# A change to a kernel

A Trainium2 kernel in raw Bass. Each change is traced through the code before it is run; then its result is given, and at the end why.

## The inputs

From the reference program:

~~~python
D_MODEL = 1024
BATCH = 1
SEQ = 256
DEPTH = 2
DEC_BATCH = 8
DEC_SEQ = 8
PAST_LEN = 2048
PAGE_SIZE = 128
GLA_HEADS = 4
GLA_DK = 64
GLA_DV = 128
GLA_RANK = 16
GLA_TAU = 16.0
GLA_CHUNK = 64
SB_HEADS = 4
SB_DIM = 64
SB_BLOCK = 128
SB_BIAS_INIT = -8.0
CONV_CH = 256
CONV_WIDTH = 31
D_FF = 2816
EPS = 1e-6
GLA_QK = GLA_HEADS * GLA_DK
GLA_V = GLA_HEADS * GLA_DV
SB_W = SB_HEADS * SB_DIM
MIX_WIDTH = GLA_V + SB_W + CONV_CH
IN_SIZES = (GLA_QK, GLA_QK, GLA_V, GLA_V, GLA_RANK, SB_W, SB_W, SB_W, 2 * CONV_CH)
IN_COLS = sum(IN_SIZES)
kernel_name = "hymba_gla_stickbreak_conformer_macaron_step"
_drawn_inputs = setup_inputs
def setup_inputs(seed: int = 0) -> dict:
    key = jax.random.key(seed)
    keys = jax.random.split(key, 32)
    f32 = jnp.float32
    nrm = lambda i, shape, scale: jax.random.normal(keys[i], shape, f32) * scale
    gain = lambda i, shape: 1.0 + 0.02 * jax.random.normal(keys[i], shape, f32)
    n_pages = PAST_LEN // PAGE_SIZE
    n_used = DEC_BATCH * n_pages
    n_pool = n_used + (n_used + 3) // 4
    page_table = jax.random.permutation(keys[4], n_pool)[:n_used].reshape(DEC_BATCH, n_pages).astype(jnp.int32)
    L, D, F = DEPTH, D_MODEL, D_FF
    return {
        'x_prompt': nrm(0, (BATCH, SEQ, D), 1.0),
        'x_sample': nrm(1, (DEC_BATCH, DEC_SEQ, D), 1.0),
        'cache_sb_k': nrm(2, (L, n_pool, PAGE_SIZE, SB_HEADS, SB_DIM), 1.0),
        'cache_sb_v': nrm(3, (L, n_pool, PAGE_SIZE, SB_HEADS, SB_DIM), 1.0),
        'page_table': page_table,
        'state_gla': nrm(5, (L, DEC_BATCH, GLA_HEADS, GLA_DK, GLA_DV), 1.0),
        'state_conv': nrm(6, (L, DEC_BATCH, CONV_WIDTH - 1, CONV_CH), 0.5),
        'ffn1_norm_pre': gain(7, (L, D)),
        'ffn1_norm_post': gain(8, (L, D)),
        'ffn1_w_gate': nrm(9, (L, D, F), D ** -0.5),
        'ffn1_w_up': nrm(10, (L, D, F), D ** -0.5),
        'ffn1_w_down': nrm(11, (L, F, D), F ** -0.5),
        'mix_norm_pre': gain(12, (L, D)),
        'mix_norm_post': gain(13, (L, D)),
        'w_in': nrm(14, (L, D, IN_COLS), D ** -0.5),
        'gla_w_a2': nrm(15, (L, GLA_RANK, GLA_QK), GLA_RANK ** -0.5),
        'gla_b_a': nrm(16, (L, GLA_QK), 0.1),
        'gla_norm': gain(17, (L, GLA_V)),
        'sb_bias': SB_BIAS_INIT + nrm(28, (L, SB_HEADS), 0.1),
        'conv_w': nrm(18, (L, CONV_WIDTH, CONV_CH), CONV_WIDTH ** -0.5),
        'conv_b': nrm(19, (L, CONV_CH), 0.02),
        'conv_norm_g': gain(20, (L, CONV_CH)),
        'conv_norm_b': nrm(21, (L, CONV_CH), 0.02),
        'w_out': nrm(22, (L, MIX_WIDTH, D), MIX_WIDTH ** -0.5),
        'ffn2_norm_pre': gain(23, (L, D)),
        'ffn2_norm_post': gain(24, (L, D)),
        'ffn2_w_gate': nrm(25, (L, D, F), D ** -0.5),
        'ffn2_w_up': nrm(26, (L, D, F), D ** -0.5),
        'ffn2_w_down': nrm(27, (L, F, D), F ** -0.5),
    }
def setup_inputs(seed=0):
    import zlib
    import numpy as np
    out = dict(_drawn_inputs(seed))
    spreads = {}
    factors = {'ffn1_norm_post': 2.881,
     'gla_norm': 14.361,
     'sb_bias': 8.0,
     'conv_norm_g': 16.857,
     'conv_norm_b': 16.859,
     'ffn2_norm_pre': 3.912,
     'ffn2_norm_post': 16.243,
     'mix_norm_post': 3.111}
    for name, (base, spread) in spreads.items():
        noise = np.random.default_rng([zlib.crc32(name.encode()), seed]).standard_normal(out[name].shape)
        drawn = base * np.exp(spread * noise) if base else spread * noise
        out[name] = __import__('jax').numpy.asarray(drawn.astype(out[name].dtype))
    for name, factor in factors.items():
        out[name] = (out[name] * factor).astype(out[name].dtype)
    return out
~~~

## The kernel

This version passes the check below. Parts that the changes do not touch are left out, as marked.

~~~python
from contextlib import ExitStack
import numpy as np
import concourse.bass as bass
from concourse import mybir
ALU = mybir.AluOpType
ACT = mybir.ActivationFunctionType
F32 = mybir.dt.float32
F32R = mybir.dt.float32r
U8 = mybir.dt.uint8
I32 = mybir.dt.int32
P = 128
D = 1024
# ... lines 13 to 17 left out
DB, DT = 8, 8
TS = DB * DT
T = TP + TS
NT = 3
G = 4
PAGES = 16
# ... lines 24 to 58 left out
    parts, at, n = [], {}, 0
# ... lines 60 to 63 left out
        at[name] = (n, n + a.shape[1])
# ... lines 65 to 96 left out
cso_turned cso_placed loga_pre loga_x loga_neg loga_l b_ready qk_d qk_e qk_ready qk_used att_done rect_done gates_ready khat_d khat_e khat_ready
# ... lines 98 to 100 left out
zn_prod zn_neg zn_l zn_lw wn_ready wn_turned wn_placed
# ... lines 102 to 104 left out
def per_layer():
    n = dict(state_loaded=64, state_out=80, st_out=32, conv_out=48, cst_turned=1, cst_placed=4, rs_placed=2, cleared=9, zin_act=6,
             zin_dve=NIN - 6, glu_ready=2, loga_pre=1, loga_x=2, loga_neg=1, loga_l=1, b_ready=2, qk_d=7, qk_e=7, qk_ready=7, qk_used=12,
# ... lines 108 to 110 left out
             pz_neg=3, pz_l=3, pz_sp=3, pz_cum=1, pz_lw=3, pz_w=3, po_prod=1, po_done=1, zn_prod=1, zn_neg=1, zn_l=1, zn_lw=1,
             wn_ready=1, wn_turned=1, wn_placed=1, sk_turned=1, sk_placed=2, cso_turned=1, cso_placed=2, v_turned=6, v_placed=18,
             kz_loaded=256, ks_loaded0=448, ks_loaded1=448, kp_loaded0=448, kp_loaded1=448, vs_loaded00=256, vs_loaded01=256, vs_loaded10=256, vs_loaded11=256, vp_loaded00=256, vp_loaded01=256, vp_loaded10=256, vp_loaded11=256,
             kt_turned=64, kt_copied=64, kt_used=16, z_placed=ITS, z_l=ITS, lw_ready=ITS, w_ready=ITS, wt_turned=ITS,
             wt_placed=ITS, v_used=2 * ITS, oq_placed=2, oq_turned=2, so_done=8, mix_hi=8, mix_lo=8)
# ... lines 116 to 139 left out
TURNS = {7: (0,), 8: (1,), 9: (2,), 10: (3, 4), 11: (5,), 12: (6, 7), 13: (8,), 14: (9,), 15: (10,), 16: (11,), 17: (12,), 18: (13,),
         19: (14,), 20: (15,), 21: (16,), 22: (17,)}
KEYS_EARLY = ((0,), (0, 1))
SLOT_OF = {h: m for m, hs in TURNS.items() for h in hs}
WEIGHTS_AT = {14: (2, 3), 16: (1, 4), 18: (0, 5), 20: (6,)}
MEAN_BANK = (3, 5, 0, 1)
class Steps:
# ... lines 147 to 154 left out
    def settle(self):
        self.eng.wait_ge(*self.last)
# ... lines 157 to 162 left out
def build(nc, ins, outs):
# ... lines 164 to 219 left out
    zn = sb("zn", [P, DB // G, TS], at=a)
# ... lines 221 to 229 left out
    dd = sb("dd", [P, 2, 2, T], at=a)
# ... lines 231 to 245 left out
    wT = sb("wT", [P, ITS, 4, P], at=[a[0]])
    yt = sb("yt", [P, NT, D], at=[a[0]])
    z_ = sb("z_", [P, ITS, 512], at=a)
# ... lines 249 to 278 left out
    sm = {name: stack.enter_context(nc.semaphore(name)) for name in SEMAPHORES.split()}
# ... lines 280 to 289 left out
    with nc.Block() as block:
        @block.sync
        def _(sp_):
# ... lines 293 to 316 left out
            for l in range(L):
                U = l * U_END
                def at(name, n):
                    return sm[name], l * per[name] + n
# ... lines 321 to 357 left out
                for m in range(7, 20):
                    load_in(m + 3)
                    for h in range(4, 2 * ITS):
                        if SLOT_OF[h - 2] == m:
                            keys(h)
                for it in range(ITS):
# ... lines 364 to 366 left out
                sp_.wait_ge(*at("v_used", 2 * ITS - 2))
# ... lines 368 to 379 left out
        def _(pool):
# ... lines 381 to 388 left out
            for l in range(L):
                U = l * U_END
                def at(name, n):
                    return sm[name], l * per[name] + n
# ... lines 393 to 449 left out
                for h in range(2, 2 * ITS):
# ... lines 451 to 462 left out
                for it in range(ITS):
# ... lines 464 to 473 left out
        def _(pe):
# ... lines 475 to 646 left out
            for l in range(L):
# ... lines 648 to 650 left out
                def at(name, n):
                    return sm[name], l * per[name] + n
# ... lines 653 to 755 left out
                def new_weights():
                    pe.wait_ge(*at("wn_ready", 1))
                    for g in range(DB // G):
                        last = pe.transpose(bank[6][0:TS, g * P:(g + 1) * P], zn[:, g, :], cst_("ident"))
# ... lines 760 to 785 left out
                def turn_khat():
                    pe.wait_ge(*at("khat_ready", 2))
                    pe.wait_ge(*at("rect_done", 6))
                    pe.wait_ge(*at("z_placed", ITS))
# ... lines 790 to 832 left out
                for m in range(4, NIN):
# ... lines 834 to 843 left out
                    h, last_h = TURNS[m][0], TURNS[m][-1]
                    if h < 2 * ITS:
# ... lines 846 to 870 left out
                    if last_h < 2 * ITS:
# ... lines 872 to 1034 left out
        def _(act):
            A = Steps(act, sm["act_step"])
# ... lines 1037 to 1046 left out
            def rsqrt(mean, out, tmp, done):
                A(nsa(tmp, mean, ACT.Ln, bias=cst_("eps")))
                A.settle()
                return A(nsa(out, tmp, ACT.Exp, scale=-0.5), done)
# ... lines 1051 to 1127 left out
                exp_ln()
                for n in range(KD):
                    for m in range(3):
                        if 3 * n + m + LEAD < 3 * KD + 5:
                            hi(Ud + 3 * n + m + LEAD)
                    evac_f(M, n, Ud + 3 * n + 2, bank[n % 4 if k2 < 2 * L - 1 else n % 2])
                if k2 < 2 * L - 1:
                    post_norm(M)
            exp_ln()
            for l in range(L):
                U = l * U_END
                M1 = 3 * l + 1
                def at(name, n):
                    return sm[name], l * per[name] + n
                def par(name, c):
                    return par_all[:, l, PAR[name] + c:PAR[name] + c + 1]
                ffn(2 * l, 3 * l, U)
                entry(M1, U + U_IN, bank[7])
                def place_state():
                    act.wait_ge(*at("cst_turned", 1))
                    act.wait_ge(*at("cleared", 2))
                    for g in range(2):
                        for c in range(2):
                            dst = ext[:, c, HALO + TP:].rearrange("p (b t) -> p b t", b=DB)[:, 4 * g:4 * g + 4, 0:HALO]
                            A(nsa(dst, bank[7][:, (2 * g + c) * 120:(2 * g + c + 1) * 120].rearrange("p (b t) -> p b t", b=4), ACT.Copy), sm["cst_placed"])
                    A(nsa(rsT[:, 0:2], bank[7][:, 480:482], ACT.Copy), sm["rs_placed"])
                    A(nsa(rsT[0:TS, 2:3], bank[7][0:TS, 482:483], ACT.Copy), sm["rs_placed"])
                def place_queries():
                    act.wait_ge(*at("cleared", 3))
                    act.wait_ge(*at("zin_dve", 2))
                    for h2 in range(2):
                        r = slice(h2 * DK, (h2 + 1) * DK)
                        for p_ in range(2):
                            dst = qb[r, p_, :].rearrange("p (b h q) -> p b h q", h=H, q=DT)[:, :, 2 * p_ + h2, :]
                            A(nsa(dst, qs[r, p_, TP:T].rearrange("p (b q) -> p b q", q=DT), ACT.Copy), sm["qb_ready"])
                def place_values(k_):
                    dst, c0 = (svn, k_ * P) if k_ < 2 else (gv, (k_ - 2) * P)
                    act.wait_ge(*at("v_turned", k_ + 1))
                    if k_ == 0:
                        act.wait_ge(*at("cleared", 9))
                    for n in range(NT):
                        rows = P if n < 2 else TS
                        A(nsa(dst[0:rows, n, c0:c0 + P], bank[5][0:rows, n * P:(n + 1) * P], ACT.Copy, scale=rsT[0:rows, n:n + 1]), sm["v_placed"])
                def decays(n_):
                    act.wait_ge(*at("qk_d", n_))
                    d = dd[:, n_ % 2, :, 0:T if n_ <= 3 else TP]
                    A(nsa(d, d, ACT.Abs))
                    A.settle()
                    A(nsa(d, d, ACT.Exp, scale=-1.0 / 16), sm["qk_e"])
                def place_rects(n_):
                    w = LEVELS[n_ - 1]
                    act.wait_ge(*at("qk_used", level_parts(n_)))
                    for h2 in range(2):
                        for c0 in range(0, P, 2 * w):
                            A(nsa(att[c0:c0 + w, 0:2, h2::2, c0 + w:c0 + 2 * w].rearrange("p n h t -> p (n h) t"),
                                  bank[6 + h2][c0:c0 + w, 0:4 * w].rearrange("p (a t) -> p a t", a=4), ACT.Copy), sm["rect_done"])
                def copy_keys(h, batches):
                    if h in KEYS_EARLY[l]:
                        return
                    for b in batches:
                        act.wait_ge(*at("kt_turned", 4 * h + b + 1))
                        if h >= 2:
                            act.wait_ge(*at("kt_used", h - 1))
                        A(nsa(kT[l][:, h % 2, b].rearrange("p a c -> p (a c)"), bank[2 + b % 2][:, :], ACT.Copy), sm["kt_copied"])
                def place_scores(it):
                    act.wait_ge(*at("kt_used", 2 * it + 2))
                    if it == 0:
                        act.wait_ge(*at("bq_ready", 1))
                    else:
                        act.wait_ge(*at("lw_ready", it))
                    A(nsa(z_[:, it, :], bank[4][:, :], ACT.Identity, bias=bq[:, :]))
                    A(nsa(t_[:, :], bank[4][:, :], ACT.Abs, bias=bq[:, :]), sm["z_placed"])
                def softplus(it):
                    A.settle()
                    A(nsa(t_[:, :], t_[:, :], ACT.Exp, scale=-1.0))
                    A.settle()
                    A(nsa(t_[:, :], t_[:, :], ACT.Ln, bias=1.0), sm["z_l"])
                def weights(it):
                    act.wait_ge(*at("lw_ready", it + 1))
                    A(nsa(z_[:, it, :], z_[:, it, :], ACT.Exp), sm["w_ready"])
# ... lines 1208 to 1213 stand in the diff
                    what = UNITS_IN[m][0]
                    for h in TURNS[m]:
                        if h < 2 * ITS:
# ... lines 1217 to 1224 stand in the diff
                            copy_keys(h, (2, 3))
                        if m == 7:
                            act.wait_ge(*at("zin_dve", 6))
                            A(nsa(fT[:, 4, :], fT[:, 4, :], ACT.Sigmoid), sm["glu_ready"])
                        if m == 8:
                            act.wait_ge(*at("zin_dve", 8))
                            A(nsa(fT[:, 5, :], fT[:, 5, :], ACT.Sigmoid), sm["glu_ready"])
                            exp_ln()
                            act.wait_ge(*at("zn_neg", 1))
                            A(nsa(tn[:, :, :], tn[:, :, :], ACT.Exp))
# ... lines 1235 to 1254 stand in the diff
                        A(nsa(wTn[0:TS, :, :].rearrange("p g c -> p (g c)"), bank[6][0:TS, 0:256], ACT.Copy), sm["wn_placed"])
                        act.wait_ge(*at("sk_turned", 1))
                        A(nsa(skn[:, 0:2, :], bank[7][:, :].rearrange("p (n c) -> p n c", n=2), ACT.Copy), sm["sk_placed"])
                        A(nsa(skn[0:TS, 2, :], bank[6][0:TS, 256:512], ACT.Copy), sm["sk_placed"])
                    if m == 12:
                        decays(1)
                        act.wait_ge(*at("cso_turned", 1))
                        A(nsa(cso[0:4 * HALO, 0:2, :], bank[7][0:4 * HALO, :].rearrange("p (g c) -> p g c", g=2), ACT.Copy), sm["cso_placed"])
                        A(nsa(cso_p[0:HALO, :], bank[6][0:HALO, 0:256], ACT.Copy), sm["cso_placed"])
                        decays(2)
                    if 13 <= m < 18:
                        decays(m - 10)
                    if m == 20:
                        act.wait_ge(*at("khat_d", 2))
                        A(nsa(dd[:, 0], dd[:, 0], ACT.Exp, scale=1.0 / 16), sm["khat_e"])
                        A(nsa(dd[:, 1], bb[:, :, :], ACT.Exp, scale=1.0 / 16), sm["khat_e"])
                        A(nsa(aend[:, :, 0:2], bb[:, :, P - 1:TP:P], ACT.Exp, scale=1.0 / 16), sm["khat_e"])
                        A(nsa(aend[:, :, 2:10], bb[:, :, TP + DT - 1:T:DT], ACT.Exp, scale=1.0 / 16), sm["khat_e"])
                    if m in (19, 20):
                        place_rects(m - 13)
                    if 14 <= m < 20:
                        place_values(m - 14)
                    if m >= 20:
                        place_weights(m - 20)
                    if m == 22:
                        weights(7)
                    if what in ("gv", "sv"):
                        act.wait_ge(sm["w_used"], U + U_IN + m + 1)
                        A(nsa(fT[:, 4 + (m + 1) % 2, :], in_bank(m)[:, 0:T], ACT.Copy), sm["zin_act"])
                act.wait_ge(*at("knat_turned", 1))
                act.wait_ge(sm["w_used"], U + U_IN + NIN)
                A(nsa(kn[:, 0:2, :], bank[6][:, :].rearrange("p (n c) -> p n c", n=2), ACT.Copy), sm["knat_ready"])
                A(nsa(kn[0:TS, 2, :], bank[4][0:TS, 0:256], ACT.Copy), sm["knat_ready"])
                act.wait_ge(*at("s1_prod", 1))
                A(nsa(s1[:, :, :].rearrange("p a v -> p (a v)"), bank[5][:, 0:256], ACT.Copy), sm["s1_ready"])
                def squares(pair):
                    for h in pair:
                        act.wait_ge(*at("o_prod", h + 1))
                        A(nsa(osq[:, h, :], bank[O_BANK[h % 2]][:, 0:T], ACT.Square), sm["o_sq"])
                def norms(pair):
                    for h in pair:
                        act.wait_ge(*at("o_mean", h + 1))
                        rsqrt(bank[MEAN_BANK[h]][:, 0:T], osq[:, h, :], rln[:, :], sm["o_r"])
                        A.settle()
                def mix_hi(tiles):
                    for j in tiles:
                        A(nsa(hh[:, j, 0:T], fT[:, j, :], ACT.Copy), sm["mix_hi"])
                for n in range(3):
                    if n == 2:
                        squares((0, 1))
                        place_weights(3)
                    act.wait_ge(*at("pz_neg", n + 1))
                    A(nsa(ps_t[:, n, :], ps_t[:, n, :], ACT.Exp))
                    A.settle()
                    A(nsa(ps_t[:, n, :], ps_t[:, n, :], ACT.Ln, bias=1.0), sm["pz_l"])
                norms((0, 1))
                act.wait_ge(*at("zin_dve", NIN - 6))
                A(nsa(gate, gate, ACT.Silu), sm["gates_ready"])
                exp_ln()
                for n in range(3):
                    act.wait_ge(*at("pz_lw", n + 1))
                    A(nsa(ps_z[:, n, :], ps_z[:, n, :], ACT.Exp), sm["pz_w"])
                hi(U + U_OUT + 2)
                squares((2, 3))
                place_weights(4)
                act.wait_ge(*at("po_prod", 1))
                A(nsa(fT[:, 4:6, 0:TP], bank[3][:, :].rearrange("p (a t) -> p a t", a=2), ACT.Copy), sm["po_done"])
                hi(U + U_OUT + 3)
                norms((2, 3))
                for i in range(2):
                    act.wait_ge(*at("o_done", i + 1))
                    mix_hi(MIX_ORDER[i:i + 1])
                for c in range(2):
                    act.wait_ge(*at("conv_d", c + 1))
                    A(nsa(csq[:, c, :], yT[:, c, :], ACT.Square), sm["conv_v"])
                place_weights(5)
                act.wait_ge(*at("conv_var", 1))
                rsqrt(bank[5][:, 0:T], rs[:, :], rln[:, :], sm["conv_r"])
                for i in range(2, 4):
                    act.wait_ge(*at("o_done", i + 1))
# ... lines 1335 to 1337 left out
                for c in range(2):
                    A(nsa(yT[:, c, :], yT[:, c, :], ACT.Silu, bias=par("conv_norm_b", c)), sm["conv_done"])
# ... lines 1340 to 1343 left out
                act.wait_ge(*at("v_used", 2 * ITS))
# ... lines 1345 to 1361 left out
        def _(dve):
            V = Steps(dve, sm["dve_step"])
            def lo(u):
# ... lines 1365 to 1367 left out
                if u % U_END == U_IN + M_LR:
# ... lines 1369 to 1371 left out
                    V.settle()
# ... lines 1373 to 1381 left out
            def add_square(N, n):
                dve.wait_ge(sm["fsq_ready"], 9 * N + n + 1)
                V.settle()
                V(dve.tensor_tensor(ss[:, :], ss[:, :], sq[:, n % 2, :], ALU.add), sm["ss_done"])
            def sum_squares(M):
                dve.wait_ge(sm["sq_ready"], 8 * M + 8)
                V(dve.tensor_tensor(fT[:, 0:4, :], fT[:, 0:4, :], fT[:, 4:8, :], ALU.add))
                V.settle()
                V(dve.tensor_tensor(fT[:, 0:2, :], fT[:, 0:2, :], fT[:, 2:4, :], ALU.add))
                V.settle()
                V(dve.tensor_tensor(sx[:, :], fT[:, 0, :], fT[:, 1, :], ALU.add), sm["sx_done"])
            def post_norm(N, b_):
# ... lines 1394 to 1405 left out
                for half, c in enumerate((slice(0, T // 2), slice(T // 2, T))):
                    dve.wait_ge(sm["r_ready"], 3 * N + 2 + half)
                    V(dve.scalar_tensor_tensor(ht[:, 0, c], fT[:, 0, c], g0, rs[:, c], ALU.mult, ALU.mult))
                    V.settle()
# ... lines 1410 to 1442 left out
            def ffn(k2, M, U0):
# ... lines 1444 to 1448 left out
                for i in range(FT // 2):
                    for t in range(2):
# ... lines 1451 to 1464 left out
                        V.settle()
# ... lines 1466 to 1522 left out
            for l in range(L):
# ... lines 1524 to 1526 left out
                def at(name, n):
                    return sm[name], l * per[name] + n
# ... lines 1529 to 1532 left out
                def conv(k):
                    V.settle()
# ... lines 1535 to 1549 left out
                def decay(n_):
# ... lines 1551 to 1553 left out
                    V.settle()
                    V(dve.tensor_tensor(blocks(dd[:, n_ % 2], w), x, ref.to_broadcast(x.shape), ALU.subtract), sm["qk_d"])
                def scale(n_):
# ... lines 1557 to 1561 left out
                    V(dve.tensor_tensor(blocks(qt[:, i], w, 1), blocks(gq[:, :, :], w, 1), blocks(dd[:, i], w, 1), ALU.mult))
                    V(dve.tensor_tensor(blocks(kt[:, i], w, 0), blocks(gk[:, :, :], w, 0), blocks(dd[:, i], w, 0), ALU.mult), sm["qk_ready"])
# ... lines 1564 to 1584 left out
                def log_weights(it):
# ... lines 1586 to 1588 left out
                    V.settle()
                    later = sn[:, it // 4, 0:1] if it % 4 == 0 else s_[1 - it % 2][:, 0:1]
                    V(dve.tensor_tensor_scan(s[:, ::-1], cst_("ones", cols=1).to_broadcast([P, 512]), t_[:, ::-1], later, ALU.mult, ALU.add))
                    V.settle()
# ... lines 1593 to 1596 left out
                V.settle()
# ... lines 1598 to 1601 left out
                for m in range(7, NIN):
                    if m == 8:
                        dve.wait_ge(*at("zn_prod", 1))
                        V(dve.scalar_tensor_tensor(zn[:, :, :].rearrange("p g c -> p (g c)"), bank[5][:, 0:2 * TS], bq[:, :], cst_("new_mask"), ALU.add, ALU.add))
                        V.settle()
                        V(dve.scalar_tensor_tensor(tn[:, :, :], zn[:, :, :], -1.0, zn[:, :, :], ALU.mult, ALU.min), sm["zn_neg"])
                        dve.wait_ge(*at("cst_placed", 4))
                        for c in range(2):
# ... lines 1610 to 1614 left out
                            V.settle()
                            V(dve.tensor_copy(cst[:, c, 0:DB * HALO].rearrange("p (b t) -> p b t", b=DB),
                                              ext[:, c, HALO + TP:].rearrange("p (b t) -> p b t", b=DB)[:, :, DT:]), sm["conv_packed"])
                    if m == 9:
                        dve.wait_ge(*at("zn_l", 1))
                        V(dve.scalar_tensor_tensor(tn[:, :, :], zn[:, :, :], 0.0, tn[:, :, :], ALU.max, ALU.add))
                        V.settle()
                        for g in range(DB // G):
                            V(dve.tensor_tensor_scan(sn[:, g, ::-1], cst_("ones", cols=TS), tn[:, g, ::-1], 0.0, ALU.mult, ALU.add))
                        V.settle()
                        V(dve.tensor_tensor(zn[:, :, :], zn[:, :, :], sn[:, :, :], ALU.subtract), sm["zn_lw"])
                    if m == 10:
                        dve.wait_ge(*at("loga_x", 2))
                        V(dve.scalar_tensor_tensor(dd[:, 1], dd[:, 0], -1.0, dd[:, 0], ALU.mult, ALU.min), sm["loga_neg"])
                    if m == 11:
                        dve.wait_ge(*at("loga_l", 1))
                        V(dve.scalar_tensor_tensor(dd[:, 0], dd[:, 0], 0.0, dd[:, 1], ALU.min, ALU.subtract))
                        V.settle()
                        for p_ in range(2):
                            V(dve.tensor_tensor_scan(bb[:, p_, :], cst_("gla_keep"), dd[:, 0, p_, :], 0.0, ALU.mult, ALU.add), sm["b_ready"])
# ... lines 1635 to 1647 left out
                    if m == 20:
                        V.settle()
                        for d, x in ((dd[:, 0, :, 0:TP], bb[:, :, 0:TP]), (dd[:, 0, :, TP:T], bb[:, :, TP:T])):
# ... lines 1651 to 1653 left out
                    if m == 21:
                        dve.wait_ge(*at("khat_e", 4))
                        dve.wait_ge(*at("qk_used", level_parts(6)))
                        V(dve.tensor_tensor(kt[:, 0], gk[:, :, :], dd[:, 0], ALU.mult), sm["khat_ready"])
                        V(dve.tensor_tensor(qt[:, 0], gq[:, :, :], dd[:, 1], ALU.mult), sm["khat_ready"])
# ... lines 1659 to 1666 left out
                    for h in TURNS[m]:
# ... lines 1668 to 1695 left out
                for n in range(3):
                    for h in range(H) if n == 0 else (2 * n - 2, 2 * n - 1):
                        bias = sbb[:, h:h + 1]
                        if n == 0:
                            V(dve.scalar_tensor_tensor(ps_z[:, 0, h * P:(h + 1) * P], bank[h % 2][:, h // 2 * P:(h // 2 + 1) * P], bias, cst_("causal"), ALU.add, ALU.add))
                        else:
                            c0 = (h % 2) * TP
                            o, i = ps_z[:, n, c0:c0 + TP], bank[2 + h % 2][:, h // 2 * TP:(h // 2 + 1) * TP]
                            V(dve.scalar_tensor_tensor(o[:, 0:P], i[:, 0:P], bias, cst_("causal"), ALU.add, ALU.add))
                            V(dve.tensor_scalar(o[:, P:TP], i[:, P:TP], bias, None, ALU.add))
                    V.settle()
# ... lines 1707 to 1718 left out
                def gla_gated(pair):
                    dve.wait_ge(*at("gates_ready", 1))
                    V.settle()
# ... lines 1722 to 1779 left out
ITS = DB // G * (PAGES // 4)
# ... lines 1781 to 1803 left out
~~~

## The check

Each version is built for the chip and then run in the instruction-level simulator with its race detector on. The run must end, and the outputs must be finite and agree with the reference within bounds. A version can fail by a data race, a semaphore race, a deadlock, NaN or inf, wrong values, a read of memory that it has not written, or a refusal by the build. The simulator fills memory that was never written with NaN and refuses most reads of bytes that still belong to an earlier tile.

## Change 1, to the kernel above

~~~diff
--- before.py
+++ after.py
@@ -1208,6 +1208,13 @@
                 def place_weights(it):
                     act.wait_ge(*at("wt_turned", it + 1))
                     A(nsa(wT[:, it].rearrange("p n c -> p (n c)"), bank[5][:, :], ACT.Copy), sm["wt_placed"])
+                def new_weights_and_gates():
+                    act.wait_ge(*at("zn_lw", 1))
+                    A(nsa(zn[:, :, :], zn[:, :, :], ACT.Exp), sm["wn_ready"])
+                    act.wait_ge(*at("loga_neg", 1))
+                    A(nsa(dd[:, 1], dd[:, 1], ACT.Exp))
+                    A.settle()
+                    A(nsa(dd[:, 1], dd[:, 1], ACT.Ln, bias=1.0), sm["loga_l"])
                 place_state()
                 hi(U + U_IN + 8)
                 for m in range(7, NIN):
@@ -1217,8 +1224,10 @@
                             copy_keys(h, (0, 1))
                         if m == 7:
                             place_queries()
-                        if h >= 2 and h % 2 == 0:
-                            place_scores(h // 2 - 1)
+                        if h >= 3 and h % 2:
+                            softplus((h - 1) // 2 - 1)
+                        if m == 11 and h == TURNS[m][0]:
+                            new_weights_and_gates()
                         if h == TURNS[m][0]:
                             hi(U + U_IN + m + 2)
                         if h < 2 * ITS:
@@ -1235,20 +1244,15 @@
                             A.settle()
                             A(nsa(tn[:, :, :], tn[:, :, :], ACT.Ln, bias=1.0), sm["zn_l"])
                         if h >= 2 and h % 2 == 0:
-                            softplus(h // 2 - 1)
+                            place_scores(h // 2 - 1)
+                        if h == 2 * ITS:
+                            softplus(ITS - 1)
                     for it in WEIGHTS_AT.get(m, ()):
                         weights(it)
                     if m == 9:
                         act.wait_ge(*at("loga_pre", 1))
                         for p_ in range(2):
                             A(nsa(dd[:, 0, p_, :], bank[6 + p_][:, 0:T], ACT.Identity, bias=par("gla_b_a", p_)), sm["loga_x"])
-                    if m == 10:
-                        act.wait_ge(*at("zn_lw", 1))
-                        A(nsa(zn[:, :, :], zn[:, :, :], ACT.Exp), sm["wn_ready"])
-                        act.wait_ge(*at("loga_neg", 1))
-                        A(nsa(dd[:, 1], dd[:, 1], ACT.Exp))
-                        A.settle()
-                        A(nsa(dd[:, 1], dd[:, 1], ACT.Ln, bias=1.0), sm["loga_l"])
                     if m == 11:
                         act.wait_ge(*at("wn_turned", 1))
                         act.wait_ge(*at("cleared", 7))
~~~

### Trace

1. The hunks, in order.
   - Hunk 1 adds `new_weights_and_gates()`. It holds Exp on `zn` with `wn_ready`, then Exp and Ln on `dd[:, 1]` with `loga_l`, behind waits on `zn_lw` and `loga_neg`.
   - Hunk 2 removes `place_scores(h // 2 - 1)` from the start of even turns. It adds `softplus((h - 1) // 2 - 1)` at the start of odd turns `h >= 3`, and calls the new function at the first turn of m = 11.
   - Hunk 3 puts `place_scores(h // 2 - 1)` at the end of even turns, where softplus stood. It adds `softplus(ITS - 1)` at `h == 2 * ITS`.
   - Hunk 3 also removes the m == 10 block. The buffers are `z_`, `t_`, `zn`, `dd` and bank 4; the semaphores are `z_placed`, `z_l`, `wn_ready` and `loga_l`.

2. The moved gate block. Its waits `zn_lw` 1 and `loga_neg` 1 moved with it, and so did the internal `A.settle()`. The first producer is VectorE at m = 9, the second VectorE at m = 10 after `loga_x` 2.
   - ScalarE raises `loga_x` at its own m = 9, before the new location. VectorE waits for `loga_l` at the top of m = 11, and ScalarE now raises it at the start of its m = 11 turn.
   - Before it on ScalarE stands only `softplus(1)`, which has no semaphore wait beyond its settle. Its other consumer, `pe.wait_ge(*at("wn_ready", 1))`, is answered before ScalarE itself waits for `wn_turned` at the end of m = 11. In the printed lines this closes without a cycle.

3. Do the exponentials of the block run on finished data? `zn` is written by VectorE's subtract, which carries `zn_lw`; `dd[:, 1]` by the operation with `loga_neg`. Both are waited for directly. `decays(1)`, the next ScalarE user of `dd[:, 1]`, waits for `qk_d` 1, and VectorE can only get there after `loga_l`. The move keeps its guards.

4. Counts: `ITS = DB // G * (PAGES // 4)` = 2 * 4 = 8, so `2 * ITS` = 16. `place_scores` runs at h = 2, 4, ..., 16 for iterations 0 to 7. That is eight calls, equal to `z_placed=ITS`.

5. The softplus calls by hand.
   - h = 3 (m = 10): iteration 0.
   - h = 5 (m = 11): iteration 1.
   - h = 7 (m = 12): iteration 2.
   - h = 9, 11, 13, 15 (m = 14, 16, 18, 20): iterations 3, 4, 5, 6.
   - h = 16 (m = 21): the new line gives `softplus(7)`, right after `place_scores(7)`.
   - h = 17 (m = 22): `TURNS` has `22: (17,)`. The condition `h >= 3 and h % 2` is true, and (17 - 1) // 2 - 1 = 7, so `softplus(7)` is called again.

6. Is m = 22 reached? `IN_COLS` is 256 + 256 + 512 + 512 + 16 + 768 + 512 = 2832, or 22 full groups of 128 and 16 columns. That is 23 units, m up to 22. `if m == 22: weights(7)` is also the only call that can make `w_ready` reach 8, so the loop includes m = 22. The new odd-turn call stands outside `if h < 2 * ITS`, and no line limits h to 15. The second call is real.

7. What the second call does. It runs Exp with scale -1.0 in place on `t_`, settles, then Ln in place, and raises `z_l` to 9 where `per_layer` says `z_l=ITS`, which is 8. `A.settle()` waits only for ScalarE's own latest step. Who still uses `t_` then? VectorE's `log_weights(7)` does: it scans `t_[:, ::-1]` between settles, before the `lw_ready` step. `z_l` 8, from the first call, is what announces that data.

8. Does something order ScalarE's second write after VectorE's scan?
   - For iterations after the first, the overwrite of `t_` in `place_scores(it)` is behind `act.wait_ge(*at("lw_ready", it))`. The second softplus has no such wait.
   - Between the two calls at m = 21 and 22 the printed waits are `wt_turned` 2, in `place_weights(1)`, and perhaps `w_used` if unit 21 is a `gv` or `sv` unit. Weights of iteration 1 do not depend on log weights of iteration 7, and `w_used` counts TensorE's use of a weight unit.
   - `lw_ready` 8 is first waited for in `weights(7)`, after the second softplus. The scan has no printed order against the new write. The Trainium skill's architecture page says the engines run in parallel and synchronize only through semaphores, and calls unsynced concurrent access to the same memory a real hazard. The access pair is exposed.

9. Could VectorE's queue or a hidden wait cover it? The lines placing `log_weights(7)` in VectorE's turns are left out, as are the bodies of `hi` and TensorE's part of m = 21. None of them changes that the printed ScalarE path waits for no completion of iteration 7. This is strong, though not absolute.

10. The surplus in `z_l`. In layer 1, iteration 0 needs 1 * 8 + 1 = 9. The count is already 9 at the end of layer 0, so VectorE may use `t_` before layer 1's first softplus. That is a further data race and a wait that a wrong increment meets, but it lies later than step 8's pair.

11. The delayed scores and a possible hang. At h = 2, `copy_keys(2, ...)` now precedes `place_scores(0)`. It waits for `kt_turned` up to 12 and `kt_used` 1; `place_scores(0)` needs `kt_used` 2. Whether TensorE waits for `z_placed` before turning keys of h = 2 stands in left-out lines. `place_scores(1)` at h = 4 waits for `lw_ready` 1, after `softplus(0)` at h = 3, so ScalarE has supplied its input. No cycle is visible.

12. Weighing: gate block and counts of scores hold. The duplicate `softplus(7)` at h = 17 is certain in program order, and rewrites `t_` in layer 0 with no wait on VectorE's readers. Wrong values and the shifted `z_l` of layer 1 would follow, but the first meeting should be the unordered access to `t_`. The forecast is a data race; a hang through unseen TensorE or VectorE order is the lesser alternative.

Verdict before the run: it fails with a data race (chance of passing: 4 in 100).

### Result

The version failed with a data race.

~~~text
RaceCondition: Single-core race (core 0)
READ(t__107) without proper synchronization with prior op WRITE(t__107) which is DVE instruction #437, but this READ is only synchronized with DVE instructions through #419.
Prior Instruction I-19614 : DVE TensorScalarPtr wait:S[z_l]>=8 out=[dt.float32@t__107_set:[[512, 128], [1, 512]]] in=[dt.float32@z__106_set+3584:[[4096, 128], [1, 512]], 0, dt.float32@t__107_set:[[512, 128], [1, 512]]] op0=AluOpType.max reverse0=False op1=AluOpType.add reverse1=False apply_transpose=False is_tensor_scalar_addr=False is_scalar_tensor_tensor=True is_tensor_tensor_scan=False negate_second_output=False  update:S[dve_step]++1
Current Instruction I-17045 : ACT Activation wait:S[wt_placed]>=2 out=[dt.float32@t__107_set:[[512, 128], [1, 512]]] in=[dt.float32@t__107_set:[[512, 128], [1, 512]], 0, -1, 0] func=ActivationFunctionType.Exp  update:S[act_step]++1
~~~

## Trying a fix

Step 7 found it. DVE #437 reads `z__106_set+3584`, iteration 7, and rewrites `t_` after `z_l` 8. I-17045 is the duplicate Exp at h = 17; its `wt_placed>=2` wait is the settle after `place_weights(1)`, synchronized with DVE only through #419. Bounding odd turns keeps one `softplus(7)`.

~~~diff
--- before.py
+++ after.py
@@ -1225,5 +1225,5 @@
                         if m == 7:
                             place_queries()
-                        if h >= 3 and h % 2:
+                        if 3 <= h < 2 * ITS and h % 2:
                             softplus((h - 1) // 2 - 1)
                         if m == 11 and h == TURNS[m][0]:
~~~

Odd turns now cover h = 3 to 15, iterations 0 to 6, and h = 16 covers iteration 7: eight raises, matching `z_l=ITS`, also in layer 1. Each later overwrite of `t_` by `place_scores` stays behind `lw_ready`. Every `weights(it)` still follows its softplus. The run got as far as m = 22 with the delayed scores, which speaks against a hang. What remains is layer 1, where `copy_keys` makes fewer key copies, and left-out lines; a pass is likely. Chance of passing: 88 in 100.

The patched version passed the check.

The run confirms that one `softplus(7)` per layer is enough and that the delayed scores and the moved gate block complete in the simulator in both layers; the patched version was not run on a chip. The patch cures the fault, adds no wait and gives up no part of the change. Dropping the `h == 2 * ITS` call instead would also leave one call, at h = 17; no run tested that.

## Why change 1 failed

The rule that decides the case is that two engines' accesses to the same bytes of `t_`, at least one of them a write, need a semaphore order between them. The second `softplus(7)`, at h = 17, has no such order after VectorE's `log_weights(7)`. It rests on the Trainium skill's overview and architecture pages, by which the engines are unsynchronized and meet only through semaphores.

In the passing kernel softplus ran only on even h, in the same turn as the scores of its iteration and after them, and each overwrite of `t_` by `place_scores` after the first waited for `lw_ready`. A chip would be exposed too: Exp and Ln could rewrite `t_` under VectorE. No run on a chip was made to show corrupted values.

The trace in hindsight. The forecast was right. Step 5 decided it, with steps 7 and 8 supplying the missing order. Step 2 is false in "Before it on ScalarE stands only `softplus(1)`": `copy_keys(h, (0, 1))` stands earlier in the turn, and for h = 5 it waits for `kt_turned` 21 and 22 and `kt_used` 4. Steps 7 and 8 singled out the scan; the reported pair is the max-and-add write before it and the Exp read, on the same unguarded path. Steps 8, 9 and 11 left hidden waits open. The message settles those of steps 8 and 9, and the pass of the patched version settles the hang doubt of step 11 for the simulator. The surplus `z_l` of step 10 is absent from the patched version.

To carry over. When a pipelined call moves from even to odd turns of a loop and a final call is added for the tail, list every turn up to the last table entry and compare the number of calls with the semaphore's per-layer constant. For a surplus call, also look for a wait that orders its accesses after the other engine's use of the same buffer.
